# A change to a kernel

A Trainium2 kernel in Tile. Each change is traced through the code before it is run; then its result is given, and at the end why.

## The inputs

From the reference program:

~~~python
D_MODEL = 2048
BATCH = 1
SEQ = 256
DEPTH = 1
DEC_BATCH = 8
DEC_SEQ = 4
PAST_LEN = 2048
PAGE_SIZE = 128
N_META = 16
D_FF = 256 * ((8 * D_MODEL // 3 + 255) // 256)
W_POOL = D_MODEL // 2
W_SSM = D_MODEL // 2
POOL_WINDOWS = (2, 4, 8, 16)
N_POOL_GROUPS = len(POOL_WINDOWS)
POOL_GW = W_POOL // N_POOL_GROUPS
POOL_HIST = max(POOL_WINDOWS) - 1
SSM_GS = 16
N_SSM_GROUPS = W_SSM // SSM_GS
SSM_STATE = 64
W_IN = W_POOL + W_SSM + 2 * D_MODEL
RMS_EPS = 1e-6
kernel_name = "gated_pool_s5_macaron_decoder_step"
~~~

The reference program's inputs, by name, type and shape:

~~~text
x_prompt: float32 [1, 256, 2048]
x_sample: float32 [8, 4, 2048]
state_pool: float32 [1, 8, 15, 1024]
state_ssm_re: float32 [1, 8, 64, 64]
state_ssm_im: float32 [1, 8, 64, 64]
meta_tokens: float32 [16, 2048]
norm_ffn1: float32 [1, 2048]
ffn1_w_gate: float32 [1, 2048, 5632]
ffn1_w_up: float32 [1, 2048, 5632]
ffn1_w_down: float32 [1, 5632, 2048]
norm_mix: float32 [1, 2048]
w_in: float32 [1, 2048, 6144]
b_gate: float32 [1, 4096]
pool_w: float32 [1, 4, 256, 256]
pool_scale: float32 [1, 1024]
ssm_lambda_re: float32 [1, 64, 64]
ssm_lambda_im: float32 [1, 64, 64]
ssm_log_dt: float32 [1, 64]
ssm_b_re: float32 [1, 64, 64, 16]
ssm_b_im: float32 [1, 64, 64, 16]
ssm_c_re: float32 [1, 64, 16, 64]
ssm_c_im: float32 [1, 64, 16, 64]
ssm_d: float32 [1, 1024]
glu_w: float32 [1, 1024, 1024]
glu_b: float32 [1, 1024]
w_branch_a: float32 [1, 1024, 2048]
w_branch_b: float32 [1, 1024, 2048]
w_out: float32 [1, 2048, 2048]
norm_ffn2: float32 [1, 2048]
ffn2_w_gate: float32 [1, 2048, 5632]
ffn2_w_up: float32 [1, 2048, 5632]
ffn2_w_down: float32 [1, 5632, 2048]
final_norm: float32 [2048]
~~~

## The kernel

This version passes the check below. Parts that the changes do not touch are left out, as marked.

~~~python
import math
from contextlib import ExitStack
from itertools import chain
import concourse.bass as bass
import concourse.tile as tile
from concourse import mybir
from concourse.masks import make_identity
from concourse._compat import with_exitstack
F32 = mybir.dt.float32
F32R = mybir.dt.float32r
I32 = mybir.dt.int32
AF = mybir.ActivationFunctionType
ALU = mybir.AluOpType
PSUM = bass.MemoryType.PSUM
DRAM = bass.MemoryType.DRAM
P = 128
D = 2048
KD = D // P
DFF = 5632
NF = DFF // P
NMETA = 16
NPR = 256
NB = 8
NS = 4
NT = NMETA + NPR + NB * NS
NL = NT - NMETA
S0 = NMETA + NPR
EPS = 1e-6
FC = 4
KC = 4
AHEAD = 2
RAW = 4
SETRATE = 1.25
LOWUS, SHORTUS, LONGUS = 1.135, 3.186, 3.355
TIGHT = 0.0
WP = 1024
KW = WP // P
WT = 512
HIST = 15
WINDOWS = (2, 4, 8, 16)
NJ = 32
JB = 2
NA = S0 // 16
NTV = 16 + NA
NCON = NT + NTV + 2
DIRECT = (0, 1, 2, 3, 4, 5, 6,)
DEFER = (0, 1, 2,)
LATE = 8
STIR = 7
COLS = (0, 4, 1, 5, 2, 3, 6, 7)
MAGIC = 12582912.0
RSQRT_BITS = 1597463007.0 - 2147483648.0
VROWS = {"norm_ffn1": (0, 16), "norm_mix": (16, 16), "norm_ffn2": (32, 16), "final_norm": (48, 16),
         "b_gate": (64, 32), "pool_scale": (96, 8), "ssm_d": (104, 8), "glu_b": (112, 8)}
NVEC = 120
GC = 16
PKW = GC + NT + 512
def host_consts():
    import numpy as np
    c = np.zeros((P, NCON), np.float32)
    c[:, :NT] = 1.0
    c[:, 0] = 0.0
    c[:, S0:NT:NS] = 0.0
    c[:, NT:NT + 16] = np.arange(16)
    c[:, NT + 16:NT + NTV] = 16 * np.arange(NA)
    for a in range(2):
        c[:, NT + NTV + a] = np.arange(P) // 16 % 2 == a
    return {"consts": c}
class Ctx:
    pass
def nm(g, s):
    g.uid += 1
    return f"{s}_{g.uid}"
def weight_order():
    def cols(name, c0, kd):
        return [(name, k0, KC, c0) for k0 in range(0, kd, KC)]
    def ffn_order(i):
        out = []
        down = lambda c: [(f"ffn{i}_w_down", c * FC, FC, q * 256) for q in range(8)]
        for p in range(NF // 2):
            gate, up = cols(f"ffn{i}_w_gate", p * 256, KD), cols(f"ffn{i}_w_up", p * 256, KD)
            out += [c for pair in zip(gate, up) for c in pair] if i == 1 and p == 0 else gate + up
            if p >= 3 and p % 2 == 1:
                out += down((p - 3) // 2)
        if i == 1:
            return out + down(NF // FC - 1)
        out += [("ffn2_w_down", NF - FC, FC - 1, q * 256) for q in range(8)]
        return out + [("w_last", 0, KC, t * 256) for t in range(2)]
    out = ffn_order(1)
    for p in COLS:
        out += cols("w_in", p * 256, KD)
    out += [("pool_w", 0, 4, 0), ("pool_w", 4, 4, 0)]
    for p in range(KD // 2):
        out += cols("w_in", 2 * WP + p * 256, KD)
        out += cols("w_branch_a", p * 256, KW)
    for p in range(KD // 2):
        out += cols("w_in", 2 * WP + D + p * 256, KD)
    for p in range(KW // 2):
        out += cols("glu_w", p * 256, KW)
    for p in range(KD // 2):
        out += cols("w_branch_b", p * 256, KW)
    for p in range(KD // 2):
        out += cols("w_out", p * 256, KD)
    return out + ffn_order(2)
class Weights:
    def __init__(self, g, pool):
        self.g, self.pool = g, pool
        self.order = weight_order()
        self.raw, self.parts = {}, {}
        self.loaded = self.nhi = self.nlo = self.used = 0
    def load(self):
        if self.loaded >= len(self.order):
            return
        g, i = self.g, self.loaded
        name, k0, kn, c0 = self.order[i]
        src = g.I[name][c0 // 256, k0 // KC]
        self.raw[i] = self.pool.tile([P, KC, 256], F32, tag="raw", name=nm(g, "raw"), bufs=RAW)
        g.nc.sync.dma_start(self.raw[i][:, :kn], src[:, :kn])
        self.loaded += 1
    def parted(self, i, k, src=None, first=False):
        nc = self.g.nc
        src = self.raw[i][:, k] if src is None else src
        if k == 0:
            self.parts[i] = tuple(self.pool.tile([P, KC, 256], F32R, tag=x, name=nm(self.g, x), bufs=AHEAD + 2)
# ... lines 125 to 127 left out
        hi, lo = self.parts[i]
        (nc.vector.tensor_copy if first else nc.scalar.copy)(hi[:, k], src)
        nc.vector.tensor_tensor(lo[:, k], src, hi[:, k].bitcast(F32), ALU.subtract)
        if k == KC - 1:
            self.raw.pop(i, None)
    def high(self):
        i = self.nhi
        if i < len(self.order):
            hi = self.pool.tile([P, KC, 256], F32R, tag="whi", name=nm(self.g, "whi"), bufs=AHEAD + 2)
            kn = self.order[i][2]
            self.g.nc.scalar.copy(hi[:, :kn], self.raw[i][:, :kn])
            self.parts[i] = hi
            self.nhi += 1
    def low(self):
        i = self.nlo
        if i < len(self.order):
            raw, hi = self.raw.pop(i), self.parts[i]
            self.whole = getattr(self, "whole", [])[-1:] + [raw]
            lo = self.pool.tile([P, KC, 256], F32R, tag="wlo", name=nm(self.g, "wlo"), bufs=AHEAD + 2)
            kn = self.order[i][2]
            self.g.nc.vector.tensor_tensor(lo[:, :kn], raw[:, :kn], hi[:, :kn].bitcast(F32), ALU.subtract)
            self.parts[i] = hi, lo
            self.nlo += 1
    def take(self, *key):
        i = self.used
        assert self.order[i] == key and self.nlo > i, (self.order[i], key)
        self.used += 1
        return self.parts.pop(i)
def setup(ctx, tc, I):
    g = Ctx()
    nc = tc.nc
    g.tc, g.nc, g.I = tc, nc, I
    g.uid = 0
    g.after, g.pieces = [], []
    g.front, g.side, g.rate, g.owed, g.post = None, None, 0, 0.0, []
    g.dram = ctx.enter_context(tc.tile_pool(name="dram", bufs=1, space=DRAM))
    g.const = ctx.enter_context(tc.tile_pool(name="const", bufs=1))
    g.w = Weights(g, ctx.enter_context(tc.tile_pool(name="wpool", bufs=2)))
    g.act = ctx.enter_context(tc.tile_pool(name="act", bufs=1))
    g.parts = {"X": (g.act, 2 * KD)}
    g.psum = ctx.enter_context(tc.tile_pool(name="psum", bufs=4, space=PSUM))
    g.psaux = ctx.enter_context(tc.tile_pool(name="psaux", bufs=3, space=PSUM))
    g.pslong = ctx.enter_context(tc.tile_pool(name="pslong", bufs=1, space=PSUM))
    g.downs = 0
    g.ones = g.const.tile([P, P], F32, name="ones")
    nc.vector.memset(g.ones, 1.0)
    g.vec = g.const.tile([P, NVEC], F32, name="vec")
    return g
def tables(g):
    g.ident = g.const.tile([P, P], F32, name="ident")
    make_identity(g.nc, g.ident)
def masks(g):
    g.hc = g.const.tile([P, NCON], F32, name="hc")
    g.nc.sync.dma_start(g.hc, g.I["consts"])
def vcol(g, name, i):
    c = VROWS[name][0] + i
    return g.vec[:, c:c + 1]
def step(g):
    g.w.high()
    after, g.after = g.after, []
    for f in after:
        f()
    if g.pieces:
        cost, f = g.pieces.pop(0)
        if f is not None:
            f()
        g.owed -= cost
# ... lines 195 to 198 left out
    while g.owed >= 1.0:
        cost = ahead(g)
        if cost is None:
            g.owed = min(g.owed, 1.0)
            break
        g.owed -= cost
def ahead(g):
    for lane in ("front", "side"):
        gen = getattr(g, lane)
        cost = next(gen, None) if gen is not None else None
        if cost is not None:
            return cost
        setattr(g, lane, None)
def flush(g):
    post, g.post = g.post, []
    for f in post:
        f()
def later(g, n, f):
    g.after.append(f if n == 1 else lambda: later(g, n - 1, f))
def also(g, more):
    g.front = more if g.front is None else chain(g.front, more)
def drain(g):
    while ahead(g) is not None:
        pass
    while g.after:
        g.after.pop(0)()
    while g.pieces:
        f = g.pieces.pop(0)[1]
        if f is not None:
            f()
def mm3(g, ps, wh, wl, x, start, stop):
    mm = g.nc.tensor.matmul
    mm(ps, wh, x[0], start=start, stop=False)
    mm(ps, wh, x[1], start=False, stop=False)
    mm(ps, wl, x[0], start=False, stop=stop)
def warm(g, func, pool=None):
    t = (pool or g.act).tile([P, 16 if pool else 1], F32, tag="warm", name=nm(g, "warm"))
    g.nc.scalar.activation(t[:, :1], g.ones[:, :1], func)
def bank(g, name, aux=False, pool=None):
    return (pool or (g.psaux if aux else g.psum)).tile([P, 512], F32, tag="ps", name=nm(g, name))
def part(g, which, n):
    pool, bufs = g.parts[which]
    return pool.tile([P, NT], F32R, tag=which, name=nm(g, which), bufs=bufs)[:, :n]
def split(g, src, n, which, scale=None):
    nc = g.nc
    hi, lo = part(g, which, n), part(g, which, n)
    if scale is None:
        nc.scalar.copy(hi, src)
        nc.vector.tensor_tensor(lo, src, hi.bitcast(F32), ALU.subtract)
    else:
        nc.scalar.activation(hi, src, AF.Copy, scale=scale)
        nc.vector.scalar_tensor_tensor(lo, src, scale, hi.bitcast(F32), ALU.mult, ALU.subtract)
    return hi, lo
def splits(g, srcs, n, which):
    nc = g.nc
    out = [(part(g, which, n), part(g, which, n)) for _ in srcs]
    for (hi, lo), src in zip(out, srcs):
        nc.scalar.copy(hi, src)
    for (hi, lo), src in zip(out, srcs):
        nc.vector.tensor_tensor(lo, src, hi.bitcast(F32), ALU.subtract)
    return out
class Norm:
    def __init__(self, g, gain, n, which, long=False):
        self.g, self.gain, self.n, self.which, self.long = g, gain, n, which, long
        self.x = []
        self.acc = None
        self.sqs = []
        self.r = None
        self.toks = [(0, P), (P, P), (n - P, P)]
    def add(self, xts, squares=True, late=None, gain=None):
        g, n, nc = self.g, self.n, self.g.nc
        new = [(part(g, self.which, n), part(g, self.which, n)) for _ in xts]
        gain = [vcol(g, self.gain, len(self.x) + i) for i in range(len(xts))] if gain is None else [gain]
        for (hi, lo), xt, c in zip(new, xts, gain):
            nc.scalar.activation(hi, xt, AF.Copy, scale=c)
        if squares:
# ... lines 275 to 277 left out
        def low():
            for (hi, lo), xt, c in zip(new, xts, gain):
                nc.vector.scalar_tensor_tensor(lo, xt, c, hi.bitcast(F32), ALU.mult, ALU.subtract)
        if late is None:
            low()
        else:
            late.append(low)
        self.x.extend(new)
    def square(self, xt):
        g, n, nc = self.g, self.n, self.g.nc
        if self.acc is None:
            self.acc = g.act.tile([P, NT], F32, tag="acc", name=nm(g, "acc"))[:, :n]
            nc.scalar.activation(self.acc, xt, AF.Square)
        else:
            sq = g.act.tile([P, NT], F32, tag="sq", name=nm(g, "sq"), bufs=2)[:, :n]
            nc.scalar.activation(sq, xt, AF.Square)
            self.sqs.append(sq)
    def summed(self):
        for sq in self.sqs:
            self.g.nc.vector.tensor_tensor(self.acc, self.acc, sq, ALU.add)
        self.sqs.clear()
    def inverse(self):
        g, nc = self.g, self.g.nc
        y = g.act.tile([P, 3], F32, tag="rt", name=nm(g, "rt"))
        self.summed()
        ps = bank(g, "ss", aux=True)
        for i, (t0, tn) in enumerate(self.toks):
            nc.tensor.matmul(ps[:, 2 * i:2 * i + 2], self.acc[:, t0:t0 + tn], g.ones[:, :2], start=True, stop=True)
        rsqrt(g, y, ps[:, 0:6:2], [P, 3])
        return y
    def begin(self):
        self.y = self.inverse()
    def spread(self):
        g = self.g
        pr = bank(g, "rb", pool=g.pslong if self.long else g.psaux)
        for i, (t0, tn) in enumerate(self.toks):
            g.nc.tensor.transpose(pr[:, t0:t0 + tn], self.y[:tn, i:i + 1].to_broadcast([tn, P]), g.ident[:tn, :tn])
        return pr[:, :self.n]
    def finish(self):
        self.r = self.g.act.tile([P, NT], F32, tag="rs_y", name=nm(self.g, "rs_y"), bufs=1)[:, :self.n]
        self.g.nc.vector.tensor_copy(self.r, self.spread())
def rsqrt(g, y, src, shape):
    V = g.nc.vector
    v, h, t = (g.act.tile(shape, F32, tag=f"rv{i}", name=nm(g, "rv")) for i in range(3))
    q = g.act.tile(shape, I32, tag="rq", name=nm(g, "rq"))
    V.tensor_scalar(v, src, 1.0 / D, EPS, ALU.mult, ALU.add)
    V.tensor_scalar(h, src, 0.5 / D, 0.5 * EPS, ALU.mult, ALU.add)
    V.tensor_scalar(q, v.bitcast(I32), -0.5, RSQRT_BITS, ALU.mult, ALU.add)
    cur = q.bitcast(F32)
# ... lines 327 to 331 left out
def stir(g):
    ps = bank(g, "stir", aux=True)
    for _ in range(STIR):
        g.nc.tensor.matmul(ps[:, :P], g.ones, g.ones, start=True, stop=True)
def opening(g, norm, xc, pk, sqp):
    nc, x, src = g.nc, g.x, g.I["xt"]
    names = ("ffn1_w_gate", "ffn1_w_up")
    cut = GC + NT + 256
# ... lines 340 to 348 left out
    for h in range(2):
        nc.sync.dma_start(xc[1][:, 2 * h:2 * h + 2], src[1][:, 2 * h:2 * h + 2])
    g.w.load()
    nc.sync.dma_start(xc[2], src[2])
    g.w.load()
    nc.sync.dma_start(xc[3], src[3])
    tables(g)
    masks(g)
# ... lines 357 to 367 left out
    sums = sqp.tile([P, KC, NT], F32, name="sums")
    def squares(c):
        if c == 0:
            nc.scalar.activation(sums, xc[c], AF.Square)
            return
        sq = sqp.tile([P, KC, NT], F32, tag="sqs", name=nm(g, "sqs"))
        nc.scalar.activation(sq, xc[c], AF.Square)
        nc.vector.tensor_tensor(sums, sums, sq, ALU.add)
        if c == KD // KC - 1:
            nc.vector.tensor_tensor(sums[:, :2], sums[:, :2], sums[:, 2:], ALU.add)
            norm.acc = sums[:, 0]
            nc.vector.tensor_tensor(norm.acc, sums[:, 0], sums[:, 1], ALU.add)
    def mms0(ws):
        for w, y in ((0, 0), (0, 1), (1, 0)):
            for u in range(2):
                for f in range(2):
                    fs = slice(f * P, (f + 1) * P)
                    nc.tensor.matmul(pss[u][f], ws[u][w][:, 0, fs], norm.x[0][y], start=w == y == 0, stop=False)
    def mms(c, u, ws, kk):
        for f in range(2):
            fs = slice(f * P, (f + 1) * P)
            k = c * KC + kk
            mm3(g, pss[u][f], ws[u][0][:, kk, fs], ws[u][1][:, kk, fs], norm.x[k], k == 0, k == KD - 1)
# ... lines 391 to 418 left out
    return pss, squares
def proj(g, name, c0, xs, n, kd, before=None, aux=False):
    ps = [bank(g, "pj", aux=aux)[:, :n] for _ in range(2)]
    for k0 in range(0, kd, KC):
# ... lines 423 to 432 left out
def ffn(g, pool, norm, i, hpart, done, opened=None, last=False):
# ... lines 434 to 436 left out
    held = []
    def gate_up(p):
        gs = []
        def gated():
            if norm.r is None:
                norm.finish()
            for ps in pg:
                t = pool.tile([P, NT], F32, tag="gs", name=nm(g, "gs"), bufs=2)[:, :n]
                nc.vector.tensor_tensor(t, ps, norm.r, ALU.mult)
                nc.scalar.activation(t, t, AF.Silu)
                gs.append(t)
        def upped():
            us = [pool.tile([P, NT], F32, tag="us", name=nm(g, "us"), bufs=2)[:, :n] for _ in range(2)]
            for f in range(2):
                nc.vector.tensor_tensor(us[f], pu[f], norm.r, ALU.mult)
            for f in range(2):
                if last and p == NF // 2 - 1 and f:
                    nc.vector.scalar_tensor_tensor(us[f], us[f], 0.5, gs[f], ALU.mult, ALU.mult)
                else:
                    nc.vector.tensor_tensor(us[f], us[f], gs[f], ALU.mult)
            final[:] = us[1:]
            h.extend(splits(g, us, n, hpart))
# ... lines 459 to 464 left out
            def before(c):
                if c == 0:
                    opened[1](KD // KC - 1)
                if c == 1:
                    g.post.append(norm.begin)
                if c == 2:
                    g.post.append(held[0])
# ... lines 472 to 481 left out
    def added(m, ps):
        xm = g.x[m][:, NT - n:]
        nc.vector.scalar_tensor_tensor(xm, ps, 0.5, xm, ALU.mult, ALU.add)
    def down(c):
        for q in range(8):
            wh, wl = g.w.take(f"ffn{i}_w_down", c * FC, FC, q * 256)
            pss = []
            def out(dds, m=q * 2, pss=pss):
                for dd in dds:
                    added(m + dd, pss[dd])
                if c == nchunk - 1:
                    done([m + dd for dd in dds])
            for dd in range(2):
                ds_ = slice(dd * P, (dd + 1) * P)
                ps = bank(g, "dn", pool=g.pslong if g.downs % 5 == 4 else None)[:, :n]
                g.downs += 1
                pss.append(ps)
# ... lines 499 to 502 left out
    for p in range(NF // 2):
        gate_up(p)
        if p >= 3 and p % 2 == 1:
            down((p - 3) // 2)
    if last:
        return h, final[0], added
    down(nchunk - 1)
def dexp(g, pool, dst, src):
    nc = g.nc
    shape = [P, NJ]
    a, n, q, rd = (pool.tile(shape, F32, tag=f"ex{i}", name=nm(g, "ex")) for i in range(4))
    ni = pool.tile(shape, I32, tag="exi", name=nm(g, "exi"))
    nc.vector.tensor_scalar(a, src, -100.0, 89.0, ALU.max, ALU.min)
    nc.vector.tensor_scalar(n, a, 1.4426950408889634, MAGIC, ALU.mult, ALU.add)
    nc.vector.tensor_scalar(n, n, MAGIC, -127.0, ALU.subtract, ALU.max)
# ... lines 518 to 528 left out
def ssm_setup(g):
    nc, I, tc = g.nc, g.I, g.tc
    V = nc.vector
    tt, ts_, stt = V.tensor_tensor, V.tensor_scalar, V.scalar_tensor_tensor
    C = g.const
    g.rdec = C.tile([P, NJ], F32, name="rdec")
    g.ah = C.tile([P, 2, NB, NJ], F32, name="ah")
    g.esc = [g.dram.tile([P, 3, JB, NT], F32, name=f"esc{b}") for b in range(NJ // JB)]
    g.bsc = [g.dram.tile([2, 32, 4, 2 * P], F32R, name=f"bsc{i}") for i in range(KW)]
    g.usc = [g.dram.tile([2, P, NT], F32R, name=f"usc{i}") for i in range(KW)]
    g.crs = g.dram.tile([4, 2, 2, KW, 64], F32, name="crs")
    g.csc = g.dram.tile([KW, P, 3 * P], F32, name="csc")
    tv = g.hc[:, NT:NT + NTV]
    with ExitStack() as cs_:
        sp = cs_.enter_context(tc.tile_pool(name="ssmset", bufs=1))
        T = lambda name, shape, **k: sp.tile(shape, F32, name=nm(g, name), tag=name, **k)
# ... lines 545 to 569 left out
        sp = c1.enter_context(tc.tile_pool(name="ssmtab", bufs=1))
        T = lambda name, shape, **k: sp.tile(shape, F32, name=nm(g, name), tag=name, **k)
        Tr, Ti = T("Tr", [P, NJ, NTV]), T("Ti", [P, NJ, NTV])
        HJ = NJ // 2
        for hf in range(2):
            js = slice(hf * HJ, (hf + 1) * HJ)
            sh = [P, HJ, NTV]
            u, v, n4, y2, c_ = (T(f"q{i}", sh) for i in range(5))
# ... lines 578 to 622 left out
        for b in range(NJ // JB):
# ... lines 624 to 626 left out
            er, es, ed = ee[:, 0], ee[:, 1], ee[:, 2]
            for e, x0, y0, x1, y1, op in ((er, Tr, Tr, Ti, Ti, ALU.subtract), (e0, Tr, Ti, Ti, Tr, ALU.add)):
                for jj in range(JB):
                    j = b * JB + jj
                    lo3 = lambda t: t[:, j, 0:16].unsqueeze(1).to_broadcast(s3)
                    hi3 = lambda t: t[:, j, 16:NTV].unsqueeze(2).to_broadcast(s3)
                    f3 = lambda t: t[:, jj, :S0].rearrange("p (a b) -> p a b", b=16)
                    tt(f3(e), hi3(x0), lo3(y0), ALU.mult)
                    tt(f3(t2), hi3(x1), lo3(y1), ALU.mult)
                    yield 1
                tt(e[:, :, :S0], e[:, :, :S0], t2[:, :, :S0], op)
# ... lines 638 to 665 left out
        sp = cs_.enter_context(tc.tile_pool(name="ssmmat", bufs=1))
        T = lambda name, shape, **k: sp.tile(shape, F32, name=nm(g, name), tag=name, **k)
# ... lines 668 to 670 left out
        SB = [P, KW, 64]
        bb = [T(f"bb{i}", SB) for i in range(2)]
        for i, name in enumerate(("ssm_b_re", "ssm_b_im")):
            nc.gpsimd.dma_start(bb[i], I[name])
        ps = bank(g, "ct", aux=True)
        for i, c in enumerate((cr, ci)):
            nc.tensor.transpose(ps[:NJ, i * P:(i + 1) * P], c, g.ident)
# ... lines 678 to 683 left out
        for q in range(4):
            for a in range(2):
                r0 = 32 * q + 16 * a
                src = g.crs[q, a].rearrange("i m p -> (i m p)").unsqueeze(0).to_broadcast([16, 2 * KW * 64])
                nc.gpsimd.dma_start(crb[r0:r0 + 16].rearrange("r i m p -> r (i m p)"), src)
        for _ in range(5):
            yield 1
# ... lines 691 to 712 left out
        yield 1
        cs = [T("q0", [P, KW, 4, 16])] + [T(f"bb{i}", [P, KW, 4, 16]) for i in range(2)]
        for i, name in enumerate(("ssm_c_im", "ssm_c_re")):
            nc.gpsimd.dma_start(cs[2 - i], I[name])
        for _ in range(4):
            yield 1
        tt(cs[0], cs[1], cs[2], ALU.subtract)
        yield 1
        cx = T("cx", [P, KW, 3, 4, 2, 16])
        nc.gpsimd.memset(cx, 0.0)
        yield 1
        for i in range(3):
            for a in range(2):
                rows = slice(a * 64, (a + 1) * 64)
                ts_(cx[rows, :, i, :, a], cs[i][rows], -1.0 if i == 1 else 1.0, None, ALU.mult)
                yield 1
        nc.gpsimd.dma_start(g.csc.rearrange("m p x -> p m x"), cx.rearrange("p m i q a c -> p m (i q a c)"))
        hi, lo = (sp.tile([P, KW, 2, 2, 64], F32R, name=nm(g, x), tag=x) for x in ("bhi", "blo"))
# ... lines 731 to 743 left out
INTO = (4, 7, 10, 13)
class Scan:
    def __init__(self, g, sp):
        self.g, self.sp = g, sp
        self.st = g.mix.tile([P, 2, NB + 1, NJ], F32, name="states")
        self.u = []
        self.sparts = []
        self.bs, self.cs, self.yps = {}, {}, {}
    def held(self, ps):
        u = self.sp.tile([P, NT], F32, name=nm(self.g, "u"))
        self.g.nc.scalar.copy(u, ps)
        return u
    def input(self, ps, r, u=None):
        u = self.sp.tile([P, NT], F32, name=nm(self.g, "u")) if u is None else u
        self.g.nc.vector.tensor_tensor(u, ps, r, ALU.mult)
        self.g.owed -= 0.38
        self.u.append(u)
        if len(self.u) == 1:
            self.stored(0)
            self.stacked(0)
    def load(self, sb):
        g = self.g
        ee = self.sp.tile([P, 3, JB, NT], F32, tag="ee", name=nm(g, "ee"), bufs=2)
        g.nc.gpsimd.dma_start(ee, g.esc[sb])
        return dict(ee=ee)
    def matrices(self, i, ins=True, outs=True):
        g = self.g
        if ins:
            bs = self.bs[i] = self.sp.tile([96, 4, 2 * P], F32R, tag="bs", name=nm(g, "bs"), bufs=1)
            for n, k in enumerate((0, 0, 1)):
                g.nc.gpsimd.dma_start(bs[32 * n:32 * n + 32], g.bsc[i][k])
        if outs:
            self.cs[i] = self.sp.tile([P, 3, P], F32, tag="cs", name=nm(g, "cs"), bufs=2)
            g.nc.gpsimd.dma_start(self.cs[i].rearrange("p i s -> p (i s)"), g.csc[i])
    def stored(self, i):
        g, nc = self.g, self.g.nc
        hi = self.sp.tile([P, NT], F32R, tag="uhi", name=nm(g, "uhi"), bufs=1)
        lo = self.sp.tile([P, NT], F32R, tag="ulo", name=nm(g, "ulo"), bufs=1)
        nc.scalar.copy(hi, self.u[i])
        nc.vector.tensor_tensor(lo, self.u[i], hi.bitcast(F32), ALU.subtract)
        g.owed -= 0.39
        for k, u in enumerate((hi, lo)):
            nc.gpsimd.dma_start(g.usc[i][k], u)
    def stacked(self, i):
        g, nc = self.g, self.g.nc
        self.up = self.sp.tile([96, 4, NT], F32R, tag="us", name=nm(g, "us"), bufs=1)
        for n, k in enumerate((0, 1, 0)):
            nc.gpsimd.dma_start(self.up[32 * n:32 * n + 32], g.usc[i][k].rearrange("(q r) t -> r q t", q=4))
    def into(self, i, pair, ri, half, long=False):
        g = self.g
        if "row" not in pair[half]:
            pair[half]["row"] = self.sp.tile([P, 3, JB, NT], F32, tag="row", name=nm(g, "row"), bufs=4)
        row = pair[half]["row"][:, 1 + ri]
        for jj in range(JB):
            q = half * JB + jj
            ps = bank(g, "bu", aux=True, pool=g.pslong if long and jj else None)[:, :NT]
            g.nc.tensor.matmul(ps, self.bs[i][:, q, ri * P:(ri + 1) * P], self.up[:, q], start=True, stop=True)
            g.after.append(lambda jj=jj, ps=ps: g.nc.scalar.copy(row[:, jj], ps))
            g.owed += 0.14
    def outof(self, i, pair):
        g = self.g
        self.yps[i] = bank(g, "yps", pool=g.pslong)[:, :NL]
        c = self.cs[i].rearrange("p i (q c) -> p i q c", c=32)
        used = (2, 1) if i in DIRECT else (2, 1, 0)
        g.owed += 0.54 * len(used)
        for k, h in enumerate(used):
            for half, s in enumerate(pair):
                for jj in range(JB):
                    q = half * JB + jj
                    g.nc.tensor.matmul(self.yps[i][q * 32:q * 32 + 32], c[:, h, q], s["row"][:, h, jj, NMETA:],
                                       start=k == 0, stop=k == len(used) - 1)
    def act(self, i):
        g, nc = self.g, self.g.nc
        y = g.act.tile([P, NT], F32, tag="acc", name=nm(g, "gy"))[:, :NL]
        w = g.act.tile([P, NT], F32, tag="gw", name=nm(g, "gw"))[:, :NL]
        stt = nc.vector.scalar_tensor_tensor
        hi, lo = self.kept[i] if i < KW - 2 else (part(g, "Y", NL), part(g, "Y", NL))
        self.sparts.append((hi, lo))
        scale = 2.0 * 0.044715 * math.sqrt(2.0 / math.pi)
        return [(0.41, lambda: stt(y, self.u[i][:, NMETA:], vcol(g, "ssm_d", i), self.yps[i], ALU.mult, ALU.add)),
                (0, None),
                (0, lambda: nc.scalar.activation(w, y, AF.Square)),
                (0.37, lambda: stt(w, w, 1.0 / 0.044715, y, ALU.add, ALU.mult)),
                (0, None),
                (0, lambda: nc.scalar.activation(w, w, AF.Sigmoid, scale=scale)),
                (0.37, lambda: nc.vector.tensor_tensor(y, y, w, ALU.mult)),
                (0, None),
                (0, lambda: nc.scalar.copy(hi, y)),
                (0.37, lambda: nc.vector.tensor_tensor(lo, y, hi.bitcast(F32), ALU.subtract))]
    def rows(self, sb, s):
        g, nc = self.g, self.g.nc
        tt = nc.vector.tensor_tensor
        ee, row = s["ee"], s["row"]
        js = slice(sb * JB, (sb + 1) * JB)
        d0 = self.sp.tile([P, JB, NT], F32, tag="d0", name=nm(g, "d0"), bufs=1)
        fl = lambda x: x.rearrange("p j t -> p (j t)")
        flat = lambda x: x.rearrange("p k j t -> p k (j t)")
        one, two = row[:, 0], row[:, 1:3]
        both = lambda x: x.unsqueeze(1).to_broadcast([P, 2] + list(x.shape[1:]))
        def decays():
            for jj in range(JB):
                j = sb * JB + jj
                nc.scalar.activation(d0[:, jj], g.hc[:, :NT], AF.Copy, scale=g.rdec[:, j:j + 1])
        def turned():
            decays()
            tt(flat(two), both(fl(one)), flat(two), ALU.subtract)
            new = two[:, :, :, S0::NS]
            tt(new, new, g.ah[:, :, :, js].rearrange("p r b j -> p r j b"), ALU.add)
        def scan(k):
            x = fl(row[:, k])
            nc.vector.tensor_tensor_scan(x, fl(d0), x, 0.0, ALU.mult, ALU.add)
        def back():
            x, e = (y.rearrange("p k j t -> p (k j) t")[:, :, NMETA:] for y in (row, ee))
            tt(x, x, e, ALU.mult)
        st = self.st[:, :, :, js].rearrange("p r k j -> p r j k")
        def states():
            tt(st, both(one[:, :, S0 - 1::NS]), two[:, :, :, S0 - 1::NS], ALU.subtract)
        def direct():
            x = two[:, :, :, NMETA:]
            tt(x, x, both(one[:, :, NMETA:]), ALU.subtract)
            copy = lambda: nc.scalar.activation(st, two[:, :, :, S0 - 1::NS], AF.Copy, scale=-1.0)
            g.after.append(lambda: g.after.append(copy))
        last = (1.33, direct) if sb * JB // 4 in DIRECT else (0.14, states)
        return [(0.70, lambda: tt(fl(one), fl(two[:, 0]), fl(two[:, 1]), ALU.add)),
                (1.97, lambda: tt(row.rearrange("p k j t -> p (k j t)"), row.rearrange("p k j t -> p (k j t)"),
                                  ee.rearrange("p k j t -> p (k j t)"), ALU.mult)),
                (1.59, turned),
                (1.335, lambda: scan(2)),
                (1.335, lambda: scan(1)),
                (0.70, lambda: tt(one[:, :, NMETA:], two[:, 1, :, NMETA:], two[:, 0, :, NMETA:], ALU.add)),
                (1.88, back),
                last]
    def first(self):
        self.matrices(0)
        self.pair = [self.load(0), self.load(1)]
    def begin(self, c):
        if c == 0:
            self.stored(1)
            return
        if c < 3:
            for h in range(4 // JB):
                self.into(0, self.pair, 2 - c, h, bool(h))
        else:
            self.stacked(1)
            self.matrices(1, outs=False)
    def run(self):
        half = 4 // JB
        nb = NJ // JB
        pair = self.pair
        done = None
        for i in range(KW):
            nxt = [{} for _ in range(half)]
            for h in range(half):
                sb = i * half + h
                rows = self.rows(sb, pair[h])
                if sb >= 1 and sb + 1 < nb:
                    new = self.load(sb + 1)
                    (nxt[0] if h else pair[1])["ee"] = new["ee"]
                for n, (cost, row) in enumerate(rows):
                    row()
                    at = h * len(rows) + n
                    if at == 2 and done is not None:
                        self.outof(i - 1, done)
                        self.g.pieces += self.act(i - 1)
                    if at == 5 and i + 1 < KW:
                        self.matrices(i + 1, ins=False)
                    if i + 1 < KW and at in INTO:
                        k = INTO.index(at)
                        self.into(i + 1, nxt, 1 - k % 2, k // 2)
                    if at == 1 and i + 2 < KW:
                        self.stored(i + 2)
                    if at == 14 and i + 2 < KW:
                        self.stacked(i + 2)
                        self.matrices(i + 2, outs=False)
                    yield cost
            done, pair = pair, nxt
        for _ in range(2):
            yield 2.0
        self.outof(KW - 1, done)
        self.g.pieces += self.act(KW - 1)
    def store(self, O):
        for ri in range(2):
            self.g.nc.gpsimd.dma_start(O[4 + ri], self.st[:, ri].rearrange("p k j -> p (k j)"))
class Pool:
    def __init__(self, g, O):
        self.g, self.O = g, O
        pool, bufs = g.parts["Y"]
        T = lambda: pool.tile([P, NT], F32, tag="Y", name=nm(g, "pt"), bufs=bufs)
        self.u, self.d = [T(), T()], T()
        self.s = [T(), T()]
        LE = HIST + NS
        cut = lambda t, k: t[:, k * NB * LE:(k + 1) * NB * LE].rearrange("p (b t) -> p b t", t=LE)
        self.both = [T(), T()]
        self.ends = [[cut(t, 0), cut(t, 1)] for t in self.both]
        t2 = T()
        self.f = [cut(t2, 0), cut(t2, 1)]
        self.free = self.s + [self.d, t2, self.both[0]] + self.u + [self.both[1]]
        self.parts = [(part(g, "Y", NL), part(g, "Y", NL)) for _ in range(KW)]
        self.LE = LE
    def fetch(self, p):
        self.g.nc.gpsimd.dma_start(self.both[p % 2][:, :2 * NB * self.LE], self.g.I["state_pool"][p])
    def run(self, p, pss, norm, out):
        g, nc, e = self.g, self.g.nc, self.ends[p % 2]
        if norm.r is None:
            norm.finish()
        for u, ps in zip(self.u, pss):
            nc.vector.tensor_tensor(u, ps, norm.r, ALU.mult)
        for u, end in zip(self.u, e):
            nc.scalar.copy(end[:, :, HIST:], u[:, S0:].rearrange("p (b s) -> p b s", s=NS))
        yield 0.77
# ... lines 954 to 977 left out
    def keep(self, p):
        dma, O = self.g.nc.gpsimd.dma_start, self.O
        for f in range(2):
            dma(O[2][2 * p + f], self.u[f][:, S0 - HIST:S0])
        dma(O[3][p], self.both[p % 2][:, :2 * NB * self.LE])
def mixer(g, norm, O, ps0):
    nc = g.nc
    live = [(a[:, NMETA:], b[:, NMETA:]) for a, b in norm.x]
    msc = [g.dram.tile([P, NL], F32, name=f"msc{m}") for m in range(KD)]
    gsc = [g.dram.tile([P, NL], F32, name=f"gsc{m}") for m in range(KD)]
    zsc = {m: g.dram.tile([P, NL], F32, name=f"zsc{m}") for p in DEFER for m in (2 * p, 2 * p + 1)}
    merged = []
    Z = lambda: g.act.tile([P, NT], F32, tag="sq", name=nm(g, "z"), bufs=2)
    with ExitStack() as cm:
        g.mix = cm.enter_context(g.tc.tile_pool(name="mix", bufs=1))
        with ExitStack() as cs:
            sp = cs.enter_context(g.tc.tile_pool(name="scan", bufs=1))
# ... lines 995 to 1016 left out
            def mixed():
                for q in range(4):
# ... lines 1019 to 1023 left out
                    for f in range(2):
                        ps = bank(g, "pw")[:, :NL]
                        for k in range(2):
                            fs = slice(f * P, (f + 1) * P)
                            kk = 2 * (q % 2) + k
                            mm3(g, ps, wh[:, kk, fs], wl[:, kk, fs], dparts[2 * q + k], k == 0, k == 1)
# ... lines 1030 to 1043 left out
            T = lambda: g.parts["Y"][0].tile([P, NT], F32, tag="Y", name=nm(g, "za"), bufs=2 * KD)[:, :NL]
            spare = [(T(), T()) for _ in range(2)]
            for p in range(KD // 2):
                pg = proj(g, "w_in", 2 * WP + p * 256, live, NL, KD)
                zs = spare[p % 2]
                def gate(p=p, pg=pg, zs=zs):
                    for f in range(2):
                        nc.scalar.copy(zs[f], pg[f])
                    if p in DEFER:
                        later(g, 1, lambda: [nc.sync.dma_start(zsc[2 * p + f], zs[f]) for f in range(2)])
                        return
                    def scaled():
                        for z in zs:
                            nc.vector.tensor_tensor(z, z, norm.r[:, NMETA:], ALU.mult)
                            g.owed -= 0.37
                    later(g, 1, scaled)
                    later(g, 3, lambda: [nc.scalar.activation(z, z, AF.Sigmoid, bias=vcol(g, "b_gate", 2 * p + f))
                                         for f, z in enumerate(zs)])
# ... lines 1062 to 1070 left out
                    def product():
                        for f in range(2):
                            nc.vector.tensor_tensor(zs[f], t[f], zs[f], ALU.mult)
                            g.owed -= 0.37
# ... lines 1075 to 1079 left out
                def gated(p=p, pg=pg):
                    for f in range(2):
                        z = Z()[:, :NL]
                        nc.scalar.copy(z, pg[f])
                        nc.sync.dma_start(gsc[2 * p + f], z)
# ... lines 1085 to 1087 left out
        mixb = cm.enter_context(g.tc.tile_pool(name="mixb", bufs=1))
        scan.store(O)
        s2, held = [], {}
        for p in DEFER:
            T = lambda name: mixb.tile([P, NL], F32, name=nm(g, name))
# ... lines 1093 to 1096 left out
        def gates(p):
            for f, (z, t) in enumerate(held[p]):
                nc.vector.tensor_tensor(z, z, norm.r[:, NMETA:], ALU.mult)
                nc.scalar.activation(z, z, AF.Sigmoid, bias=vcol(g, "b_gate", 2 * p + f))
            later(g, 1, lambda: [nc.vector.tensor_tensor(t, t, z, ALU.mult) for z, t in held[p]])
        for n, p in enumerate(DEFER):
            later(g, 2 + n, lambda p=p: gates(p))
        for p in range(KW // 2):
            ps = proj(g, "glu_w", p * 256, scan.sparts, NL, KW)
            def glu(p=p, ps=ps):
                z, y = [Z()[:, :NL] for _ in range(2)], [mixb.tile([P, NL], F32, tag="y", name=nm(g, "y"), bufs=2) for _ in range(2)]
                for f in range(2):
                    m = 2 * p + f
                    hi, lo = scan.sparts[m]
                    nc.scalar.activation(z[f], ps[f], AF.Sigmoid, bias=vcol(g, "glu_b", m))
                    nc.vector.tensor_tensor(y[f], hi.bitcast(F32), lo.bitcast(F32), ALU.add)
                for f in range(2):
                    nc.vector.tensor_tensor(y[f], y[f], z[f], ALU.mult)
                s2.extend(splits(g, y, NL, "Y"))
            g.post.append(glu)
        for p in range(KD // 2):
            T = lambda name: mixb.tile([P, NL], F32, tag=name, name=nm(g, name), bufs=4)
            zm = []
            for f in range(2):
                z, ma = T("zb"), held[p][f][1] if p in held else T("ma")
                nc.gpsimd.dma_start(z, gsc[2 * p + f])
                if p not in held:
                    nc.gpsimd.dma_start(ma, msc[2 * p + f])
                zm.append((z, ma))
            def opened(p=p, zm=zm):
                for f, (z, _) in enumerate(zm):
                    nc.vector.tensor_tensor(z, z, norm.r[:, NMETA:], ALU.mult)
                    nc.scalar.activation(z, z, AF.Sigmoid, bias=vcol(g, "b_gate", KD + 2 * p + f))
            g.post.append(opened)
            ps = proj(g, "w_branch_b", p * 256, s2, NL, KW)
            def merge(ps=ps, zm=zm):
                for f, (z, ma) in enumerate(zm):
                    nc.vector.tensor_tensor(z, ps[f], z, ALU.mult)
                    nc.vector.tensor_tensor(z, z, ma, ALU.add)
                merged.extend(splits(g, [z for z, _ in zm], NL, "X"))
# ... lines 1137 to 1139 left out
class Final:
    def __init__(self, g, ctx, O):
        self.g, self.O = g, O
        nc, I = g.nc, g.I
        yp = self.yp = ctx.enter_context(g.tc.tile_pool(name="yout", bufs=1))
        T = lambda name, shape, dt=F32: yp.tile(shape, dt, name=nm(g, name))
        self.ys = [T("y", [P, D]) for _ in range(2)] + [T("y", [P, WT])]
        self.gain, self.gain4 = T("gain", [P, D]), T("gain4", [P, WT])
        nc.gpsimd.dma_start(self.gain, I["gains"].to_broadcast([P, D]))
        for b in range(4):
            nc.gpsimd.dma_start(self.gain4[b * 32:b * 32 + 32], I["gains"][:, b * WT:(b + 1) * WT].to_broadcast([32, WT]))
# ... lines 1151 to 1157 left out
    def turn(self, t, m, ps):
        x = self.g.x[m][:, NMETA + t * P:NMETA + (t + 1) * P] if t < 2 else self.xs[:, m].rearrange("p b t -> p (b t)")
        self.g.nc.tensor.matmul(ps[:, m % 4 * P:(m % 4 + 1) * P], x, self.g.ident, start=m % 4 == 0, stop=False,
                                is_transpose=True)
    def last(self, t, b, ps, h, ws):
        mm = self.g.nc.tensor.matmul
        flat = lambda w: w[:, 2 * (b % 2):2 * (b % 2) + 2].rearrange("p k c -> p (k c)")
        hh, hl = (x[:, t * P:(t + 1) * P] for x in h)
        wh, wl = (flat(w) for w in ws[b // 2])
        mm(ps, hh, wh, start=False, stop=False)
        mm(ps, hl, wh, start=False, stop=False)
        mm(ps, hh, wl, start=False, stop=True)
    def lasts(self, ps, u):
        for b in range(4):
            w = self.g.w.whole[b // 2][:, 2 * (b % 2):2 * (b % 2) + 2].rearrange("p k c -> p (k c)")
            self.g.nc.tensor.matmul(ps[b * 32:b * 32 + 32], u[:, 2 * P:NL], w, start=False, stop=True)
    def cols(self, b, n=1):
        return slice(b * WT, (b + n) * WT)
    def squares(self, t, b, ps):
        self.g.nc.scalar.activation(self.junk, ps, AF.Square, accum_out=self.ss[:, t, b:b + 1])
    def weighted(self, t, b, ps):
        cs = self.cols(b)
        self.g.nc.vector.tensor_tensor(self.ys[t][:, cs], ps, self.gain[:, cs], ALU.mult)
    def inverse(self, src, between=None):
        g, V = self.g, self.g.nc.vector
        h, s, x, y0, y = (self.yp.tile([P, 1], F32, name=nm(g, name)) for name in ("h", "sq", "x", "ya", "yb"))
        g.nc.scalar.activation(s, src, AF.Sqrt, bias=self.eps, scale=1.0 / D)
        V.tensor_scalar(h, src, -0.5 / D, -0.5 * EPS, ALU.mult, ALU.add)
        if between is not None:
            between()
        V.reciprocal(y0, s)
        V.tensor_scalar(x, y0, y0, h, ALU.mult, ALU.mult)
        V.tensor_scalar(y, x, 1.5, y0, ALU.add, ALU.mult)
        return y
    def root(self, t, between=None):
        s = self.yp.tile([P, 1], F32, name=nm(self.g, "s"))
        self.g.nc.vector.tensor_reduce(s, self.ss[:, t], axis=mybir.AxisListType.X, op=ALU.add)
        return self.inverse(s, between)
    def scaled(self, t, b, r, eng):
        y = self.ys[t][:, self.cols(b)]
        if eng is self.g.nc.scalar:
            eng.activation(y, y, AF.Copy, scale=r)
        else:
            eng.tensor_scalar(y, y, r, None, ALU.mult)
    def send(self, t, b):
        cs = self.cols(b, 2)
        self.g.nc.sync.dma_start(self.O[0][0, t * P:(t + 1) * P, cs], self.ys[t][:, cs])
    def run(self, h, u, add):
        g, nc = self.g, self.g.nc
        def added(m, ps):
            add(m, ps)
            nc.gpsimd.tensor_copy(self.xs[:, m % 4, m // 4], g.x[m][:, S0:])
        x0 = None
        hl = h[NF - 1]
        for q in range(8):
            wh, wl = g.w.take("ffn2_w_down", NF - FC, FC - 1, q * 256)
            if q == 2:
                x0 = [bank(g, "o0") for _ in range(4)]
            pss = []
            for dd in range(2):
                ds_ = slice(dd * P, (dd + 1) * P)
                ps = bank(g, "dn", aux=True, pool=g.pslong if (2 * q + dd) % 4 == 3 else None)[:, :NL]
                pss.append(ps)
                for kk in range(FC - 1):
                    mm3(g, ps, wh[:, kk, ds_], wl[:, kk, ds_], h[NF - FC + kk], kk == 0, kk == FC - 2)
                if dd == 0 and q >= 3 and q % 2:
                    for m in range(2 * q - 6, 2 * q - 2):
                        self.turn(0, m, x0[m // 4])
                if q == 7:
                    if dd == 0:
                        flush(g)
                    added(2 * q + dd, ps)
            step(g)
            if q < 7:
                g.post.append(lambda q=q, pss=pss: [added(2 * q + dd, pss[dd]) for dd in range(2)])
            if q == 0:
                g.post.append(lambda: warm(g, AF.Sqrt))
        ws = [g.w.take("w_last", 0, KC, t * 256) for t in range(2)]
        for b in range(4):
            if b == 3:
                for m in range(12, KD):
                    self.turn(0, m, x0[3])
            self.last(0, b, x0[b], hl, ws)
            self.squares(0, b, x0[b])
            self.weighted(0, b, x0[b])
        r = self.root(0)
        for b in (2, 3):
            self.scaled(0, b, r, nc.vector)
        self.send(0, 2)
        x1 = [bank(g, "o1", aux=True, pool=g.pslong if b == 3 else None) for b in range(4)]
        for b in range(4):
            for m in range(4 * b, 4 * b + 4):
                self.turn(1, m, x1[b])
            self.last(1, b, x1[b], hl, ws)
            self.squares(1, b, x1[b])
            if b < 2:
                self.weighted(1, b, x1[b])
            if b == 1:
                self.scaled(0, 0, r, nc.gpsimd)
                self.scaled(0, 1, r, nc.scalar)
                self.send(0, 0)
        x2 = bank(g, "o2")
        for j in range(4):
            self.turn(2, j, x2)
        self.lasts(x2, u)
        r = self.root(1, lambda: self.weighted(1, 2, x1[2]))
        self.squares(2, 0, x2)
        tot = bank(g, "ss")
        nc.tensor.matmul(tot[:, :2], self.fold, self.ss[:, 2, :2], start=True, stop=True)
        cs = self.cols(3)
        nc.vector.scalar_tensor_tensor(self.ys[1][:, cs], x1[3], r, self.gain[:, cs], ALU.mult, ALU.mult)
        r1 = r
        self.scaled(1, 2, r1, nc.scalar)
        self.scaled(1, 0, r1, nc.gpsimd)
        self.send(1, 2)
        r = self.inverse(tot[:, :1])
        self.scaled(1, 1, r1, nc.scalar)
        self.send(1, 0)
        nc.vector.scalar_tensor_tensor(self.ys[2], x2, r, self.gain4, ALU.mult, ALU.mult)
        dst = self.O[1].rearrange("b s d -> (b s) d")
        for b in range(4):
            eng = nc.scalar if b % 2 else nc.sync
            eng.dma_start(dst[:, self.cols(b)], self.ys[2][b * 32:b * 32 + 32])
def body(ctx, tc, I, O):
    ctx.enter_context(tc.manual_schedule())
    g = setup(ctx, tc, I)
    nc = g.nc
    n1 = Norm(g, "norm_ffn1", NT, "X", long=True)
    n2 = Norm(g, "norm_mix", NT, "X")
    xsc = [g.dram.tile([P, NL], F32, name=f"xsc{m}") for m in range(KD)]
    with ExitStack() as c1:
        xpool = c1.enter_context(tc.tile_pool(name="xp1", bufs=1))
        fpool = c1.enter_context(tc.tile_pool(name="ffn1", bufs=1))
        g.parts["H"] = (fpool, 4 * FC)
        pk = xpool.tile([P, KC, PKW], F32, name="pk")
        xc = [pk[:, :, GC:GC + NT]] + [xpool.tile([P, KC, NT], F32, name=f"xc{c}") for c in range(1, KD // KC)]
        g.x = [xc[m // KC][:, m % KC] for m in range(KD)]
        sqs = ExitStack()
        sqp = sqs.enter_context(tc.tile_pool(name="sqs", bufs=1))
        opened = opening(g, n1, xc, pk, sqp)
        def started():
            sqs.close()
            g.side, g.rate = ssm_setup(g), SETRATE
        late = []
        def done(ms):
            n2.add([g.x[k] for k in ms], late=late if ms[0] >= LATE else None)
            for k in ms:
                nc.gpsimd.dma_start(xsc[k], g.x[k][:, NMETA:])
        g.started = started
        ffn(g, fpool, n1, 1, "H", done, opened)
        flush(g)
        drain(g)
# ... lines 1310 to 1312 left out
    ypool = ctx.enter_context(tc.tile_pool(name="acty", bufs=1))
    g.parts["Y"] = (ypool, 2 * KD)
    merged = mixer(g, n2, O, ps0)
    with ExitStack() as c2:
        xpool = c2.enter_context(tc.tile_pool(name="xp2", bufs=1))
        fpool = c2.enter_context(tc.tile_pool(name="ffn2", bufs=1))
        n3 = Norm(g, "norm_ffn2", NL, "Y")
        g.x = [xpool.tile([P, NT], F32, tag="x", name=f"xx{m}", bufs=KD) for m in range(KD)]
# ... lines 1321 to 1325 left out
            def out(p=p, ps=ps):
                xs = [g.x[2 * p + f][:, NMETA:] for f in range(2)]
                for f in range(2):
                    nc.vector.tensor_tensor(xs[f], ps[f], xs[f], ALU.add)
                n3.add(xs)
# ... lines 1331 to 1333 left out
INS = ["ffn1_w_gate", "ffn1_w_up", "ffn1_w_down", "w_in", "pool_w",
       "ssm_b_re", "ssm_b_im", "ssm_c_re", "ssm_c_im", "glu_w", "w_branch_a", "w_branch_b", "w_out", "ffn2_w_gate", "ffn2_w_up", "ffn2_w_down"]
OUTS = [(1, NPR, D), (NB, NS, D), (KW, P, HIST), (KW // 2, P, 2 * NB * (HIST + NS)), (P, (NB + 1) * NJ), (P, (NB + 1) * NJ)]
def laid_out(outs):
    import numpy as np
    y, ys, pp, ps, *st = (np.asarray(o) for o in outs)
    pp = pp.reshape(WP, HIST).T[None, None]
    ps = ps.reshape(KW // 2, P, 2, NB, HIST + NS)[..., NS:].transpose(3, 4, 0, 2, 1).reshape(1, NB, HIST, WP)
    st = [s.reshape(2, 64, NB + 1, NJ).transpose(2, 3, 0, 1).reshape(NB + 1, 64, 64) for s in st]
    outs = [y, ys, pp, ps] + [s[None, None, 0] for s in st] + [s[None, 1:] for s in st]
    return tuple(np.ascontiguousarray(o) for o in outs)
def kernel(**inputs):
# ... lines 1346 to 1384 left out
    I = {n: nc.dram_tensor(f"in_{n}", a.shape, mybir.dt.from_np(a.dtype), kind="ExternalInput").ap()
         for n, a in arrays.items()}
    O = [nc.dram_tensor(f"out_{i}", s, F32, kind="ExternalOutput").ap() for i, s in enumerate(OUTS)]
# ... lines 1388 to 1392 left out
~~~

## The check

Each version is built for the chip and then run in the instruction-level simulator with its race detector on. The run must end, and the outputs must be finite and agree with the reference within bounds. A version can fail by a data race, a semaphore race, a deadlock, NaN or inf, wrong values, a read of memory that it has not written, or a refusal by the build. The simulator fills memory that was never written with NaN and refuses most reads of bytes that still belong to an earlier tile. Tile gives a tile its slot at its first write; tiles of one tag take their slots in the order in which the code first writes them, while other ready work may be reordered; a deadlock over slots is found when the kernel is built.

## Change 1, to the kernel above

~~~diff
--- before.py
+++ after.py
@@ -43,7 +43,7 @@
 NA = S0 // 16
 NTV = 16 + NA
 NCON = NT + NTV + 2
-DIRECT = (0, 1, 2, 3, 4, 5, 6,)
+DIRECT = (0, 1, 2, 3, 4, 5, 6, 7)
 DEFER = (0, 1, 2,)
 LATE = 8
 STIR = 7
@@ -802,7 +802,7 @@
             g.owed += 0.14
     def outof(self, i, pair):
         g = self.g
-        self.yps[i] = bank(g, "yps", pool=g.pslong)[:, :NL]
+        self.yps[i] = bank(g, "yps", aux=i == KW - 1, pool=None if i == KW - 1 else g.pslong)[:, :NL]
         c = self.cs[i].rearrange("p i (q c) -> p i q c", c=32)
         used = (2, 1) if i in DIRECT else (2, 1, 0)
         g.owed += 0.54 * len(used)
@@ -902,7 +902,7 @@
                 for n, (cost, row) in enumerate(rows):
                     row()
                     at = h * len(rows) + n
-                    if at == 2 and done is not None:
+                    if at == 2 and done is not None and i < KW - 1:
                         self.outof(i - 1, done)
                         self.g.pieces += self.act(i - 1)
                     if at == 5 and i + 1 < KW:
@@ -916,11 +916,14 @@
                         self.stacked(i + 2)
                         self.matrices(i + 2, outs=False)
                     yield cost
-            done, pair = pair, nxt
+            if i < KW - 1:
+                done, pair = pair, nxt
         for _ in range(2):
             yield 2.0
-        self.outof(KW - 1, done)
-        self.g.pieces += self.act(KW - 1)
+        self.outof(KW - 2, done)
+        self.outof(KW - 1, pair)
+        for i in (KW - 2, KW - 1):
+            self.g.pieces.append((0, lambda i=i: self.g.pieces.__setitem__(slice(0, 0), self.act(i))))
     def store(self, O):
         for ri in range(2):
             self.g.nc.gpsimd.dma_start(O[4 + ri], self.st[:, ri].rearrange("p k j -> p (k j)"))
@@ -1178,27 +1181,28 @@
     def weighted(self, t, b, ps):
         cs = self.cols(b)
         self.g.nc.vector.tensor_tensor(self.ys[t][:, cs], ps, self.gain[:, cs], ALU.mult)
-    def inverse(self, src, between=None):
+    def inverse(self, src):
         g, V = self.g, self.g.nc.vector
         h, s, x, y0, y = (self.yp.tile([P, 1], F32, name=nm(g, name)) for name in ("h", "sq", "x", "ya", "yb"))
         g.nc.scalar.activation(s, src, AF.Sqrt, bias=self.eps, scale=1.0 / D)
         V.tensor_scalar(h, src, -0.5 / D, -0.5 * EPS, ALU.mult, ALU.add)
-        if between is not None:
-            between()
         V.reciprocal(y0, s)
         V.tensor_scalar(x, y0, y0, h, ALU.mult, ALU.mult)
         V.tensor_scalar(y, x, 1.5, y0, ALU.add, ALU.mult)
         return y
-    def root(self, t, between=None):
+    def root(self, t):
         s = self.yp.tile([P, 1], F32, name=nm(self.g, "s"))
         self.g.nc.vector.tensor_reduce(s, self.ss[:, t], axis=mybir.AxisListType.X, op=ALU.add)
-        return self.inverse(s, between)
+        return self.inverse(s)
     def scaled(self, t, b, r, eng):
         y = self.ys[t][:, self.cols(b)]
         if eng is self.g.nc.scalar:
             eng.activation(y, y, AF.Copy, scale=r)
         else:
             eng.tensor_scalar(y, y, r, None, ALU.mult)
+    def both(self, t, ps, r):
+        cs = self.cols(3)
+        self.g.nc.vector.scalar_tensor_tensor(self.ys[t][:, cs], ps, r, self.gain[:, cs], ALU.mult, ALU.mult)
     def send(self, t, b):
         cs = self.cols(b, 2)
         self.g.nc.sync.dma_start(self.O[0][0, t * P:(t + 1) * P, cs], self.ys[t][:, cs])
@@ -1239,10 +1243,11 @@
                     self.turn(0, m, x0[3])
             self.last(0, b, x0[b], hl, ws)
             self.squares(0, b, x0[b])
-            self.weighted(0, b, x0[b])
+            if b < 3:
+                self.weighted(0, b, x0[b])
         r = self.root(0)
-        for b in (2, 3):
-            self.scaled(0, b, r, nc.vector)
+        self.both(0, x0[3], r)
+        self.scaled(0, 2, r, nc.vector)
         self.send(0, 2)
         x1 = [bank(g, "o1", aux=True, pool=g.pslong if b == 3 else None) for b in range(4)]
         for b in range(4):
@@ -1250,7 +1255,7 @@
                 self.turn(1, m, x1[b])
             self.last(1, b, x1[b], hl, ws)
             self.squares(1, b, x1[b])
-            if b < 2:
+            if b < 3:
                 self.weighted(1, b, x1[b])
             if b == 1:
                 self.scaled(0, 0, r, nc.gpsimd)
@@ -1260,19 +1265,17 @@
         for j in range(4):
             self.turn(2, j, x2)
         self.lasts(x2, u)
-        r = self.root(1, lambda: self.weighted(1, 2, x1[2]))
+        r = self.root(1)
         self.squares(2, 0, x2)
         tot = bank(g, "ss")
         nc.tensor.matmul(tot[:, :2], self.fold, self.ss[:, 2, :2], start=True, stop=True)
-        cs = self.cols(3)
-        nc.vector.scalar_tensor_tensor(self.ys[1][:, cs], x1[3], r, self.gain[:, cs], ALU.mult, ALU.mult)
-        r1 = r
-        self.scaled(1, 2, r1, nc.scalar)
-        self.scaled(1, 0, r1, nc.gpsimd)
+        self.scaled(1, 0, r, nc.gpsimd)
+        self.both(1, x1[3], r)
+        self.scaled(1, 2, r, nc.scalar)
         self.send(1, 2)
+        self.scaled(1, 1, r, nc.vector)
+        self.send(1, 0)
         r = self.inverse(tot[:, :1])
-        self.scaled(1, 1, r1, nc.scalar)
-        self.send(1, 0)
         nc.vector.scalar_tensor_tensor(self.ys[2], x2, r, self.gain4, ALU.mult, ALU.mult)
         dst = self.O[1].rearrange("b s d -> (b s) d")
         for b in range(4):
~~~

### Trace

**Step 1. The hunks in order.**
- `DIRECT` gains 7. This alters `rows` for sb 14 and 15 (its last piece) and `used` in `outof(7)`.
- `outof`: the bank for i = 7 moves from `pslong` (1 slot) to `psaux` (3 slots).
- `Scan.run`: `outof(6)` is no longer issued at `at == 2` of i = 7, and `done, pair` stop rotating at i = 7.
- The tail issues `outof(6)` and `outof(7)`, and `act` is built lazily from inside `pieces`.
- `Final.inverse/root`: the `between` hook goes.
- `Final.both` is new: PSUM × r × gain over columns 3.
- `Final.run`, t = 0: column 3 uses `both`. At t = 1, `weighted(1, 2)` moves into the loop, and the scale and send order changes.

**Step 2. Is the direct form right for i = 7?** `sb * JB // 4` is 28 // 4 = 7 and 30 // 4 = 7, so both halves take `direct`, and `used` becomes (2, 1). The old sum over (2, 1, 0) uses `cs[0] = cs[1] - cs[2]`, with the sign −1 on index 1. That gives c2·r2 − c1·r1 + (c1 − c2)·r0 = c2(r2 − r0) − c1(r1 − r0). `direct` writes r1 − r0 and r2 − r0 into `two` from column 16 on, so the two forms agree. The slice `NMETA:` is 288 columns, which matches NL. Algebra closes it.

**Step 3. States for i = 7.** `states` wrote one − two at once. `copy` now writes −(two − one) two steps later, from columns 271, 275, …, 303, which are 9 columns for NB + 1 = 9. Can `scan.store(O)` read `st` before the last `copy`? Two printed `yield 2.0` follow it, then the tail. If a step runs, the outer lambda goes first and `copy` goes at the next step. If `drain` runs, `while g.after: g.after.pop(0)()` executes the outer lambda, sees the appended `copy` and executes it too. The lines just before the scan pool closes (1085 to 1087) are left out. However, the last `act` pieces, which read `u` from that pool, also had to be emitted there, and they need more steps than `copy`. Nothing printed puts `store` ahead of it.

**Step 4. Rotation of done and pair.** End of i = 5: done = pair5, pair = pair6. In i = 6 at 2, `outof(5, done)` runs. End of i = 6: done = pair6, pair = pair7. In i = 7 the pair is used by `rows`, and nothing reassigns it. The tail calls `outof(6, done)` and `outof(7, pair)`, both with the right rows. For i = 7, h = 0, `new = self.load(15)` goes to `pair[1]["ee"]`. At h = 1, sb + 1 = 16 fails the guard. No key goes missing.

**Step 5. Slots of "row" (4).** pair6 holds 2. pair7's rows are first written in i = 6 at 4 and 10, after `outof(5)` at 2 released pair5. In i = 7, `into` is guarded by `i + 1 < KW`, so no fifth row is wanted while pair6 stays live. Four live tiles fit four slots.

**Step 6. Slots of "cs" (2).** cs[6] is allocated in i = 5 at 5 and cs[7] in i = 6 at 5. cs[5] was last read at 2 of i = 6. No cs[8] follows. Holding cs[6] until the tail is safe.

**Step 7. PSUM.** `bank(g, "yps", aux=True, pool=None)` gives `None or g.psaux`, a 512-column bank. yps[6] takes `pslong`. Its former tile yps[5] is read by the first piece of `act(5)`, appended in i = 6, a whole block of rows earlier. yps[7] no longer needs that slot, so the two can coexist.

Could later psaux tiles wrap onto yps[7] before its read is emitted, leaving PE waiting on a Vector instruction issued behind it? That would take three more psaux banks. `into` has stopped by i = 7. The printed gate projection uses `aux=False`, so it draws from `psum`, and `norm.r` exists already. The branch-a call is in an omitted part. Four `psum` banks cover two gate plus two branch banks, and no printed line in the window asks for psaux.

**Step 8. Quadrants in yps.** Outputs go to `q * 32:q * 32 + 32` with `start=k == 0`. The Trainium skill's PSUM page says that clearing covers a bank × quadrant, so each q owns its group; each q has one start at k = 0 and one stop at k = 1. `len(used)` = 2 keeps that.

**Step 9. Lazy pieces.** The queue is [.., L6, L7]. `step` pops L6, then `__setitem__(slice(0, 0), act(6))` inserts ten pieces ahead of L7. The lambda binds i = 6 by default. L7 then does the same. `+=` and slice assignment both mutate the one list. In `drain`, `pop(0)[1]` removes the entry before `f()` runs, and `while g.pieces` picks up the inserted ones. `sparts` therefore receives 6 and then 7, in order.

Tag "acc" has one slot: act(7)'s y is first written after act(6)'s `lo` piece has read its y. Tag "gw" behaves alike. "Y" parts for 6 and 7 are still first written after `spare` and before the `glu` splits, provided the drain precedes `proj("glu_w")`. The old code needed the same, since `lo` was written by pieces. A new dependency is that `sparts`, which must have 8 entries by then, gets its last two only when pieces are popped. `drain` runs `ahead` to its end before the pieces, so a full drain supplies them. `drain` itself is printed; its call here is not.

**Step 10. Final, t = 0.** Columns 0 to 2 are weighted in the loop. Column 3 waits for r, then `both` writes x0[3]·r·gain. `scaled(0, 2)` follows, and `scaled(0, 3)` is gone, so nothing is scaled twice. `send(0, 2)` covers columns 2 and 3, both written before it. Columns 0 and 1 are scaled at b == 1 and sent. x0[3] keeps its psum slot until `both`. x1 uses three psaux banks plus `pslong`, and x2 and `tot` follow onto x0[0] and x0[1], already read. No cycle.

**Step 11. Final, t = 1.** `weighted` runs for b = 0, 1, 2. r comes from `root(1)` after `squares(1, 3)`. Column 0 is scaled on gpsimd (SBUF only), 3 by `both`, 2 on scalar, then `send(1, 2)`; 1 on vector, then `send(1, 0)`. Each column is scaled once, before its send. r is rebound only after that. `tot` reads `ss[:, 2, :2]` after `squares(2, 0)`, as before.

**Step 12. Legality of `both`.** It is a Vector op with one PSUM tensor, a `[P, 1]` pointer scalar and an SBUF tensor. The PSUM page allows one PSUM tensor input per Vector instruction, and the output is fp32 in SBUF. The old t = 1 line had this form. `hook` callers: the only `root` with a lambda has been replaced, and the remaining calls match the new signatures.

**Step 13. Weighing.** No fault was found. The riskiest new access is the delayed read of yps[7] in psaux, closed by `into` being guarded with `i + 1 < KW` and by the gate projection drawing from `psum`. Next is the lazy fill of `sparts`, closed by `while g.pieces` in `drain`, whose call is in an omitted line. The forecast is a pass.

Verdict before the run: it passes the check (chance of passing: 87 in 100).

### Result

The version passed the check.

## Why change 1 passed

A near version deadlocked:

~~~text
DeadlockException: Deadlock detected!
Tile gy_2126_14433 (needed by I-14474, InstTensorScalarPtr from kernel.py::823) is waiting for a slot of tag 'acc' of pool 'act' (bufs=1); all of that tag's slots are held by gy_2122_14429.
Tile raw_2154_14581 (needed by I-14582, InstDMACopy from kernel.py::118) is waiting for a slot of tag 'raw' of pool 'wpool' (bufs=4); all of that tag's slots are held by raw_2116_14379, raw_2119_14409, raw_2132_14466, raw_2151_14547.
If the tiles on a line above must be live at the same time, raise bufs= for their tag or give some of them another tag.
  line 1391, in kernel: with tile.TileContext(nc) as tc, ExitStack() as ctx:
~~~

From that version to this one:

~~~diff
--- before.py
+++ after.py
@@ -923,6 +923,6 @@
         self.outof(KW - 2, done)
         self.outof(KW - 1, pair)
-        a, b = self.act(KW - 2), self.act(KW - 1)
-        self.g.pieces += [x for two in zip(a, b) for x in two]
+        for i in (KW - 2, KW - 1):
+            self.g.pieces.append((0, lambda i=i: self.g.pieces.__setitem__(slice(0, 0), self.act(i))))
     def store(self, O):
         for ri in range(2):
~~~

The place that could most easily break is the tail of `Scan.run`, where the outputs for 6 and 7 are finished together. Each `act(i)` uses one `y` of tag "acc", which has one slot. Its first write is the opening `stt`, and its last read is the tenth piece, the `lo` subtract.

The near version queued `[x for two in zip(a, b) for x in two]`. This put `act(7)`'s opening `stt` right after `act(6)`'s, ahead of nine pieces of `act(6)`. The second `y` then waits for a slot whose release needs Vector work emitted behind the waiting instruction. The message says this: gy_2126_14433, needed by InstTensorScalarPtr I-14474, waits for 'acc' with bufs=1, held by gy_2122_14429. That these are the `y` of 7 and of 6 is likely, from their names and order. The 'raw' line is likely a consequence, since weight loading stalls too.

In the passing version, popping the first lambda makes `__setitem__(slice(0, 0), self.act(i))` insert all ten pieces of 6 before the lambda of 7. The last read of the first `y` is therefore emitted before the second `y` is written. The rule comes from the code's `bufs=1` pool and the message.

The trace in hindsight. Step 9 decided it: it names the one-slot tag "acc" and has act(7)'s y written only after act(6)'s `lo` piece has read its y. The near version fails on exactly that order. Recounted: ten pieces per `act`, nine state columns from 271 to 303, 288 live columns, four "row" tiles in four slots. Step 3 leans on left-out lines for the close of the scan pool, step 7 for the branch-a call, and step 9 for the call of `drain`. The pass settles those three for this build and simulator run. On the chip they are not run.

To carry over. When two lists of deferred pieces are merged or reordered under `manual_schedule`, check every one-slot tag that both use: where the last read of the first tile and the first write of the second are on one engine, the read must be emitted before the write.
